# A change to a kernel

A Trainium2 kernel in raw Bass. Each change is traced through the code before it is run; then its result is given, and at the end why.

## The reference

~~~python
import math
import jax, jax.numpy as jnp
from jax import lax
import numpy as np
D_MODEL = 1024
BATCH = 1
SEQ = 512
DEPTH = 2
CHUNK = 64
N_MIXERS = 2
N_A = (DEPTH + 1) // 2
N_B = DEPTH // 2
N_HEADS_A = 16
HEAD_DIM_A = D_MODEL // N_HEADS_A
Q_BLOCK = 128
D_RNN = D_MODEL
N_BLOCKS_B = 8
BLOCK_B = D_RNN // N_BLOCKS_B
CONV_B = 4
LRU_C = 8.0
D_FF = 2816
CONV_F = 3
D_PLE = 256
LN_EPS = 1e-5
ALPHA = (2.0 * DEPTH) ** 0.25
BETA = (8.0 * DEPTH) ** -0.25
kernel_name = "fox_rglru_deepnorm_convffn_hybrid"
def layer_norm(x, g, b):
    xf = x.astype(jnp.float32)
    mu = jnp.mean(xf, axis=-1, keepdims=True)
    xc = xf - mu
    var = jnp.mean(xc * xc, axis=-1, keepdims=True)
    y = xc * lax.rsqrt(var + LN_EPS) * g.astype(jnp.float32) + b.astype(jnp.float32)
    return y.astype(x.dtype)
def causal_dwconv(x, w, b):
    k, c = w.shape
    y = lax.conv_general_dilated(
        x, w[:, None, :].astype(x.dtype), window_strides=(1,), padding=[(k - 1, 0)],
        dimension_numbers=("NWC", "WIO", "NWC"), feature_group_count=c)
    return y + b.astype(x.dtype)
def forgetting_attention(x, w_in, b_f, w_out):
    bsz, s, _ = x.shape
    h, dh = N_HEADS_A, HEAD_DIM_A
    proj = x @ w_in
    q, k, v, fg = jnp.split(proj, [D_MODEL, 2 * D_MODEL, 3 * D_MODEL], axis=-1)
    q = q.reshape(bsz, s, h, dh).transpose(0, 2, 1, 3)
    k = k.reshape(bsz, s, h, dh).transpose(0, 2, 1, 3)
    v = v.reshape(bsz, s, h, dh).transpose(0, 2, 1, 3)
    log_f = jax.nn.log_sigmoid((fg + b_f).astype(jnp.float32))
    c = jnp.cumsum(log_f, axis=1).transpose(0, 2, 1)
    n_blk = s // Q_BLOCK
    qb = q.reshape(bsz, h, n_blk, Q_BLOCK, dh).transpose(2, 0, 1, 3, 4)
    cb = c.reshape(bsz, h, n_blk, Q_BLOCK).transpose(2, 0, 1, 3)
    pos_k = jnp.arange(s)
    scale = 1.0 / math.sqrt(dh)
    def one_block(args):
        q_i, c_i, i = args
        logits = jnp.einsum("bhqd,bhkd->bhqk", q_i, k).astype(jnp.float32) * scale
        logits = logits + c_i[..., None] - c[:, :, None, :]
        pos_q = i * Q_BLOCK + jnp.arange(Q_BLOCK)
        mask = pos_k[None, :] <= pos_q[:, None]
        logits = jnp.where(mask, logits, -jnp.inf)
        probs = jax.nn.softmax(logits, axis=-1)
        return jnp.einsum("bhqk,bhkd->bhqd", probs.astype(v.dtype), v)
    o = lax.map(one_block, (qb, cb, jnp.arange(n_blk)))
    o = o.transpose(1, 0, 3, 2, 4).reshape(bsz, s, D_MODEL)
    return o @ w_out
def rglru_block(x, w_in, conv_w, conv_b, w_a, b_a, w_i, b_i, lam, w_out):
    bsz, s, _ = x.shape
    proj = x @ w_in
    xb, gb = jnp.split(proj, [D_RNN], axis=-1)
    xb = causal_dwconv(xb, conv_w, conv_b)
    xh = xb.reshape(bsz, s, N_BLOCKS_B, BLOCK_B)
    r = jax.nn.sigmoid(jnp.einsum("bsnc,ncd->bsnd", xh, w_a) + b_a).reshape(bsz, s, D_RNN)
    ig = jax.nn.sigmoid(jnp.einsum("bsnc,ncd->bsnd", xh, w_i) + b_i).reshape(bsz, s, D_RNN)
    log_a = -LRU_C * r.astype(jnp.float32) * jax.nn.softplus(-lam.astype(jnp.float32))
    a = jnp.exp(log_a)
    mult = jnp.sqrt(-jnp.expm1(2.0 * log_a))
    u = mult * (ig * xb).astype(jnp.float32)
    def combine(left, right):
        a1, b1 = left
        a2, b2 = right
        return a1 * a2, a2 * b1 + b2
    _, hseq = lax.associative_scan(combine, (a, u), axis=1)
    y = hseq.astype(x.dtype) * jax.nn.gelu(gb)
    return y @ w_out
def conv_ffn(x, w_up, conv_w, conv_b, w_down):
    hdn = x @ w_up
    hdn = causal_dwconv(hdn, conv_w, conv_b)
    val, gate = jnp.split(hdn, [D_FF], axis=-1)
    return (jax.nn.gelu(gate) * val) @ w_down
def setup_inputs(seed: int = 0) -> dict:
    key = jax.random.key(seed)
    ks = jax.random.split(key, 32)
    f32 = jnp.float32
    nrm = lambda k, shape, sc: jax.random.normal(k, shape, f32) * sc
    x = nrm(ks[0], (BATCH, SEQ, D_MODEL), 1.0)
    p = nrm(ks[1], (DEPTH, BATCH, SEQ, D_PLE), 1.0)
    col_scale = jnp.concatenate([
        jnp.ones((2 * D_MODEL,), f32),
        jnp.full((D_MODEL,), BETA, f32),
        jnp.full((N_HEADS_A,), 0.1, f32)])
    a_w_in = nrm(ks[2], (N_A, D_MODEL, 3 * D_MODEL + N_HEADS_A), D_MODEL ** -0.5) * col_scale
    a_b_f = jnp.linspace(1.0, 6.0, N_HEADS_A, dtype=f32)[None, :] + nrm(ks[3], (N_A, N_HEADS_A), 0.1)
    a_w_out = nrm(ks[4], (N_A, D_MODEL, D_MODEL), D_MODEL ** -0.5 * BETA)
    b_w_in = nrm(ks[5], (N_B, D_MODEL, 2 * D_RNN), D_MODEL ** -0.5)
    b_conv_w = nrm(ks[6], (N_B, CONV_B, D_RNN), CONV_B ** -0.5)
    b_conv_b = nrm(ks[7], (N_B, D_RNN), 0.02)
    b_w_a = nrm(ks[8], (N_B, N_BLOCKS_B, BLOCK_B, BLOCK_B), BLOCK_B ** -0.5)
    b_b_a = nrm(ks[9], (N_B, N_BLOCKS_B, BLOCK_B), 0.02)
    b_w_i = nrm(ks[10], (N_B, N_BLOCKS_B, BLOCK_B, BLOCK_B), BLOCK_B ** -0.5)
    b_b_i = nrm(ks[11], (N_B, N_BLOCKS_B, BLOCK_B), 0.02)
    a_pow_c = jax.random.uniform(ks[12], (N_B, D_RNN), f32, 0.9, 0.999)
    a_base = a_pow_c ** (1.0 / LRU_C)
    b_lam = jnp.log(a_base) - jnp.log1p(-a_base)
    b_w_out = nrm(ks[13], (N_B, D_RNN, D_MODEL), D_RNN ** -0.5 * BETA)
    f_w_up = nrm(ks[14], (DEPTH, D_MODEL, 2 * D_FF), D_MODEL ** -0.5)
    f_conv_w = nrm(ks[15], (DEPTH, CONV_F, 2 * D_FF), CONV_F ** -0.5)
    f_conv_b = nrm(ks[16], (DEPTH, 2 * D_FF), 0.02)
    f_w_down = nrm(ks[17], (DEPTH, D_FF, D_MODEL), D_FF ** -0.5 * BETA)
    ln1_g = 1.0 + nrm(ks[18], (DEPTH, D_MODEL), 0.02)
    ln1_b = nrm(ks[19], (DEPTH, D_MODEL), 0.02)
    ln2_g = 1.0 + nrm(ks[20], (DEPTH, D_MODEL), 0.02)
    ln2_b = nrm(ks[21], (DEPTH, D_MODEL), 0.02)
    ple_w = nrm(ks[22], (DEPTH, D_PLE, D_MODEL), D_PLE ** -0.5 * BETA)
    ple_gate_w = nrm(ks[23], (DEPTH, D_MODEL, D_MODEL), D_MODEL ** -0.5)
    ple_gate_b = nrm(ks[24], (DEPTH, D_MODEL), 0.02)
    return {"x": x, "p": p,
            "a_w_in": a_w_in, "a_b_f": a_b_f, "a_w_out": a_w_out,
            "b_w_in": b_w_in, "b_conv_w": b_conv_w, "b_conv_b": b_conv_b,
            "b_w_a": b_w_a, "b_b_a": b_b_a, "b_w_i": b_w_i, "b_b_i": b_b_i,
            "b_lam": b_lam, "b_w_out": b_w_out,
            "f_w_up": f_w_up, "f_conv_w": f_conv_w, "f_conv_b": f_conv_b, "f_w_down": f_w_down,
            "ln1_g": ln1_g, "ln1_b": ln1_b, "ln2_g": ln2_g, "ln2_b": ln2_b,
            "ple_w": ple_w, "ple_gate_w": ple_gate_w, "ple_gate_b": ple_gate_b}
def reference(x, p, a_w_in, a_b_f, a_w_out,
              b_w_in, b_conv_w, b_conv_b, b_w_a, b_b_a, b_w_i, b_b_i, b_lam, b_w_out,
              f_w_up, f_conv_w, f_conv_b, f_w_down,
              ln1_g, ln1_b, ln2_g, ln2_b,
              ple_w, ple_gate_w, ple_gate_b):
    for i in range(DEPTH):
        j = i // N_MIXERS
        if i % N_MIXERS == 0:
            m = forgetting_attention(x, a_w_in[j], a_b_f[j], a_w_out[j])
        else:
            m = rglru_block(x, b_w_in[j], b_conv_w[j], b_conv_b[j], b_w_a[j], b_b_a[j],
                            b_w_i[j], b_b_i[j], b_lam[j], b_w_out[j])
        x = layer_norm(ALPHA * x + m, ln1_g[i], ln1_b[i])
        ff = conv_ffn(x, f_w_up[i], f_conv_w[i], f_conv_b[i], f_w_down[i])
        x = layer_norm(ALPHA * x + ff, ln2_g[i], ln2_b[i])
        gate = jax.nn.sigmoid(x @ ple_gate_w[i] + ple_gate_b[i])
        x = x + gate * (p[i] @ ple_w[i])
    return x
_drawn_inputs = setup_inputs
def setup_inputs(seed=0):
    import zlib
    import numpy as np
    out = dict(_drawn_inputs(seed))
    spreads = {}
    factors = {'b_conv_b': 2.724, 'b_b_a': 64.0, 'b_b_i': 52.981, 'f_conv_b': 6.27, 'ple_gate_b': 8.0}
    for name, (base, spread) in spreads.items():
        noise = np.random.default_rng([zlib.crc32(name.encode()), seed]).standard_normal(out[name].shape)
        drawn = base * np.exp(spread * noise) if base else spread * noise
        out[name] = __import__('jax').numpy.asarray(drawn.astype(out[name].dtype))
    for name, factor in factors.items():
        out[name] = (out[name] * factor).astype(out[name].dtype)
    return out
~~~

## The kernel

This version passes the check below. Parts that the changes do not touch are left out, as marked.

~~~python
from contextlib import ExitStack
import concourse.bass as bass
from concourse import mybir
F32 = mybir.dt.float32
F32R = mybir.dt.float32r
BF16 = mybir.dt.bfloat16
ALU = mybir.AluOpType
ACT = mybir.ActivationFunctionType
AX_X = mybir.AxisListType.X
P = 128
SEQ = 512
D_MODEL = 1024
DEPTH = 2
HEADS = 16
HEAD_DIM = D_MODEL // HEADS
# ... lines 16 to 19 left out
LN_EPS = 1e-5
ALPHA = (2.0 * DEPTH) ** 0.25
KT = D_MODEL // P
FT = D_FF // P
PAIRS = HEADS // 2
QT = SEQ // P
UNIT = KT * P
TOGETHER = 5
OUT_TOGETHER = (5, 7)
SHIFT_TILES = 3
SLOTS = 4
# ... lines 31 to 36 stand in the diff
def _columns():
    at = 0
    for layer in range(DEPTH):
        for name, n in (("ln1_g", KT), ("ln1_b", KT), ("ln2_g", KT), ("ln2_b", KT), ("gate_b", KT),
                        ("conv", 2 * FT * (CONV_F + 1))):
            COLS[name, layer] = at
# ... lines 43 to 47 left out
N_COLS = _columns()
# ... lines 49 to 61 left out
def plan():
    whole = [UNIT]
    down = [8 * P, 7 * P, 7 * P]
# ... lines 65 to 73 left out
        before, at = list(filled), first
# ... lines 75 to 83 left out
def hybrid_trunk_kernel(nc, xT, pT, w_square, w_down, w_forget, b_forget, w_lru, columns, outT):
    phases = plan()
    with ExitStack() as ctx:
        def sem(name):
            return ctx.enter_context(nc.semaphore(name))
# ... lines 89 to 91 left out
        at = [start]
        def place(name, shape, dt, where=None):
            n = 4 if dt != BF16 else 2
            for k in shape[1:]:
                n *= k
            n = (n + 63) // 64 * 64
            where = at if where is None else where
            t = nc.alloc_sbuf_tensor_at(name, shape, dt, offset=where[0])
            where[0] += n
            assert where[0] <= start + size, name
            return t
        x = place("x", [P, KT, SEQ], F32)
        x_hi_at = at[0]
        x_hi = place("x_hi", [P, KT, SEQ], F32R)
# ... lines 106 to 108 left out
        w_lo = place("w_lo", [P, SLOTS, UNIT], F32R)
        cols = place("cols", [P, N_COLS], F32)
        mean_of = place("mean_of", [P, P], F32)
        ident = place("ident", [P, P], F32)
        ident_bf = place("ident_bf", [P, P], BF16)
# ... lines 114 to 126 stand in the diff
        a = [tmp_at]
        p_hi = place("p_hi", [P, 2, SEQ], F32R, a)
        p_lo = place("p_lo", [P, 2, SEQ], F32R, a)
        shared = at[0]
        a = [shared]
# ... lines 132 to 140 left out
        v_tok = place("v_tok", [P, QT, P], F32, a)
        tri = QT * (QT + 1) // 2 * P
# ... lines 143 to 167 left out
        banks = [ctx.enter_context(nc.psum_tensor(f"bank{n}", [P, SEQ], F32)) for n in range(8)]
        c_dram = nc.dram_tensor("forget_rows", (HEADS, SEQ), F32, kind="Internal").ap()
        unit_loaded = [sem(f"unit_loaded{s}") for s in range(SLOTS)]
        unit_split = sem("unit_split")
        unit_used = sem("unit_used")
        inputs_loaded = sem("inputs_loaded")
        consts_set = sem("consts_set")
        x_hi_ready, x_lo_ready = sem("x_hi_ready"), sem("x_lo_ready")
        mix_hi_ready, mix_lo_ready = sem("mix_hi_ready"), sem("mix_lo_ready")
        fg_done, fg_abs, fg_exp, fg_rows = sem("fg_done"), sem("fg_abs"), sem("fg_exp"), sem("fg_rows")
        fg_stored, row_loaded = sem("fg_stored"), sem("row_loaded")
        q_read, kv_read = sem("q_read"), sem("kv_read")
        vt_done, vt_read = sem("vt_done"), sem("vt_read")
        s_done, max_ready, exp_ready, probs_ready = (sem("s_done"), sem("max_ready"), sem("exp_ready"),
                                                     sem("probs_ready"))
# ... lines 183 to 193 stand in the diff
        p_loaded, p_hi_ready, p_lo_ready, gated, emb_added = (
            sem(n) for n in ("p_loaded", "p_hi_ready", "p_lo_ready", "gated", "emb_added"))
        lru_w_loaded = [sem(f"lru_w_loaded{n}") for n in range(2)]
        lam_exp, lam_abs = sem("lam_exp"), sem("lam_abs")
        rg_first, rg_conv, rg_gates, rg_sig, rg_sqrt, rg_gelu, rg_y = (
            sem(n) for n in ("rg_first", "rg_conv", "rg_gates", "rg_sig", "rg_sqrt", "rg_gelu", "rg_y"))
        rg_x_read, rg_g_read, emb_done = sem("rg_x_read"), sem("rg_g_read"), sem("emb_done")
        stored = sem("stored")
# ... lines 202 to 209 left out
        def _(sp):
            sp.dma_start(x[:], xT).then_inc(inputs_loaded, 16)
            sp.dma_start(cols[:], columns).then_inc(inputs_loaded, 16)
# ... lines 213 to 215 left out
            for name, ph in phases.items():
                base = square_first[0]
                n = len(ph.slots)
                with sp.Fori(0, ph.iters) as i:
                    for r, s in enumerate(ph.slots):
                        sp.wait_ge(unit_split, ph.slot_free(i, r))
                        w = ph.widths[r]
                        if name.startswith("down"):
                            c = tail(ph.widths, r)
                            src = w_down[bass.ds(i * (n // 3) + (int(name[-1]) * KT + r // 3), 1), :, c:c + w]
                        else:
                            src = w_square[bass.ds(i * n + (base + r), 1), :, :]
                        sp.dma_start(stage[:, s, 0:w],
                                     src.rearrange("a p n -> (a p) n")).then_inc(unit_loaded[s], 16)
# ... lines 230 to 234 left out
                if not name.startswith("down"):
                    square_first[0] += ph.iters * n
            for m in range(KT):
                sp.wait_ge(emb_added, 4 + KT + m + 1)
                sp.dma_start(outT[m], x[:, m, :]).then_inc(stored, 16)
            sp.wait_ge(stored, 16 * KT)
        @block.gpsimd
        def _(pool):
            pool.sem_inc(unit_split, SLOTS)
# ... lines 244 to 249 stand in the diff
            pool.drain()
            pool.memset(q_ext[HEAD_DIM:HEAD_DIM + 1, :, :], 1.0)
            pool.drain()
            for m in (ident, ident_bf):
                pool.affine_select(out=m[:], in_=m[:], compare_op=ALU.is_equal, fill=0.0, base=0,
# ... lines 255 to 258 left out
            pool.sem_inc(consts_set, 1)
            for ph in phases.values():
                with pool.Fori(0, ph.iters) as i:
                    for r, s in enumerate(ph.slots):
                        w = ph.widths[r]
                        pool.wait_ge(unit_loaded[s], ph.fills(i, r) * 16)
                        pool.wait_ge(unit_used, ph.slot_free(i, r))
                        pool.tensor_tensor(waiter[:], waiter[:], waiter[:], ALU.mult)
# ... lines 267 to 269 left out
                        pool.tensor_tensor(w_lo[:, s, 0:w], stage[:, s, 0:w], w_hi[:, s, 0:w].bitcast(F32),
                                           ALU.subtract).then_inc(unit_split, 1)
        @block.tensor
        def _(pe):
            pe.sem_inc(unit_used, SLOTS)
            def unit_ready(ph, i, r):
                pe.wait_ge(unit_split, ph.done(i, r))
# ... lines 277 to 280 left out
            def whole_tile(ph, i, r, bank, hi, lo, beside={}):
                unit_ready(ph, i, r)
                for k in range(KT):
                    if k - 1 in beside:
                        beside[k - 1]()
                    mm = three(banks[bank][:], ph.slots[r], k * P, hi[:, k, :], lo[:, k, :], k == 0, k == KT - 1)
                mm.then_inc(unit_used, 1)
# ... lines 288 to 299 stand in the diff
                mm = pe.matmul(banks[0][0:HEADS, :], wf[:, k, :], x[:, k, :], start=(k == 0), stop=(k == KT - 1))
            mm.then_inc(fg_done, 1)
            qkv = phases["qkv"]
            S_AT = [(3, 384), (4, 0), (3, 0), (2, 0)]
            def project(j, r, bank, beside={}):
                whole_tile(qkv, j, r, bank, x_hi, x_lo, beside)
            def scores(j, h):
# ... lines 307 to 311 left out
                for t in (3, 2, 0, 1):
                    bank, c = S_AT[t]
                    w = (t + 1) * P
                    pe.matmul(banks[bank][:, c:c + w], q_ext[0:HEAD_DIM + 1, h, t * P:(t + 1) * P],
                              k_ext[0:HEAD_DIM + 1, h, 0:w], start=True, stop=False, skip_group_check=True)
                    mm = pe.matmul(banks[bank][:, c + w - P:c + w], ident_bf[:], mask_bf[:], start=False,
                                   stop=True, skip_group_check=True)
                mm.then_inc(s_done, 1)
            PT_AT = [(5, 0), (6, 0), (5, 0), (5, 256)]
            def turn_probs(j, h, step):
# ... lines 322 to 324 left out
                for kt in ((0,), (1,), (2, 3))[step]:
                    bank, c = PT_AT[kt]
                    for t in range(kt, QT):
                        a0 = (t * (t + 1) // 2 + kt) * P
                        mm = pe.transpose(banks[bank][:, c + (t - kt) * P:c + (t - kt + 1) * P],
                                          probs[:, h, a0:a0 + P], ident[:])
                mm.then_inc(pt_done, 1)
            def sum_values(j, h, tiles):
                if h == 0 and tiles[0] == 0:
                    pe.wait_ge(vt_read, j + 1)
                for kt in tiles:
                    w, c0 = (QT - kt) * P, sum(QT - t for t in range(kt)) * P
                    pe.wait_ge(pt_read, j * 6 + (h * 3 + min(kt, 2) + 2))
                    mm = pe.matmul(banks[7][h * HEAD_DIM:(h + 1) * HEAD_DIM, kt * P:SEQ],
                                   v_tok[:, kt, h * HEAD_DIM:(h + 1) * HEAD_DIM], probs_t[:, c0:c0 + w],
                                   start=(kt == 0), stop=(kt == QT - 1), skip_group_check=True)
                if tiles[-1] == QT - 1:
                    mm.then_inc(pv_done, 1)
            def turn_values(j):
                pe.wait_ge(kv_read, j * 2 + 2)
                pe.wait_ge(o_read, j + 1)
                for t in range(QT):
                    mm = pe.transpose(banks[7][:, t * P:(t + 1) * P], v_chan[:, t * P:(t + 1) * P], ident[:])
                mm.then_inc(vt_done, 1)
            def head(j, h, at):
# ... lines 350 to 352 left out
                beside = {}
# ... lines 354 to 370 left out
            EARLY_OUT = [(k, r) for r in range(3) for k in range(KT - 1)]
            def early_out(r, beside):
                unit_ready(phases["out0"], 0, r)
                for k, _ in EARLY_OUT[:KT - 1]:
# ... lines 375 to 378 left out
                    if k in beside:
                        beside[k]()
            scores(PAIRS - 1, 0)
            pe.wait_ge(kv_read, PAIRS * 2)
            early_out(0, {TURN_AT: lambda: turn_values(PAIRS - 1)})
            scores(PAIRS - 1, 1)
# ... lines 385 to 391 stand in the diff
                    pe.wait_ge(tile_read[name], r + 1)
                steps = [(k, r) for k in range(together) for r in range(4)]
                steps += [(k, r) for r in range(4) for k in range(together, KT)]
                steps = [step for step in steps if step not in started]
                waited = set()
                for k, r in steps:
                    if k == 0 and bank_free is not None:
                        bank_free(r)
                    if k not in waited:
                        waited.add(k)
                        pe.wait_ge(ready, count + k + 1)
                    mm = three(banks[r][:], ph.slots[r], k * P, hi[:, k, :], lo[:, k, :], k == 0, k == KT - 1)
                    if k == KT - 1:
                        mm.then_inc(unit_used, 1)
                if between is not None:
                    between()
# ... lines 408 to 415 stand in the diff
                for part in range(3):
                    r = half * 3 + part
                    unit_ready(ph, i, r)
                    for c in range(ph.widths[r] // P):
                        if k >= FT - 4:
                            pe.wait_ge(h_lo_ready, layer * FT + 2 + k + 1)
                        mm = three(banks[half][:], ph.slots[r], c * P, h_hi[:, k, :], h_lo[:, k, :],
# ... lines 423 to 428 stand in the diff
                        down_tile(name, layer, i, half)
            def ple_tiles(name, layer, a, b):
                ph = phases[name]
                for m in range(a, b):
                    r, c = m // 4, m % 4
                    if c == 0:
                        unit_ready(ph, 0, r)
                    pe.wait_ge(p_lo_ready, (layer + 1) * 2)
                    if m >= 4:
                        pe.wait_ge(tile_read[name], m - 3)
                    for k in range(2):
                        mm = three(banks[2 + m % 4][:], ph.slots[r], (c * 2 + k) * P, p_hi[:, k, :], p_lo[:, k, :],
                                   k == 0, k == 1)
                    mm.then_inc(emb_done, 1)
                    if c == 3:
                        pe.wait_ge(emb_done, layer * KT + m + 1)
                        pe.sem_inc(unit_used, 1)
                if b == KT:
# ... lines 447 to 465 stand in the diff
            rest_of_layer(0)
            rg = phases["rg"]
            pe.sem_inc(rg_gates, 2)
            def rg_gate_products(i, half):
                pe.wait_ge(rg_conv, i * 2 + (half + 1))
# ... lines 471 to 475 left out
            def rg_round(i, first):
                for r in range(4):
# ... lines 478 to 482 left out
                    whole_tile(rg, i, r, r, next_hi, next_lo,
# ... lines 484 to 493 left out
        def _(dve):
            def log1p_twice(q, e, den, q2, acc):
                dve.tensor_scalar(den, e, 2.0, None, ALU.add)
                dve.drain()
                dve.reciprocal(q2, den)
                dve.drain()
                dve.tensor_tensor(q, e, q2, ALU.mult)
                dve.drain()
                dve.tensor_tensor(q2, q, q, ALU.mult)
                dve.drain()
                dve.tensor_scalar(acc, q2, LOG1P_TERMS[-1], None, ALU.mult)
                dve.drain()
                for c in LOG1P_TERMS[-2:0:-1]:
                    dve.scalar_tensor_tensor(acc, acc, c, q2, ALU.add, ALU.mult)
                    dve.drain()
                dve.scalar_tensor_tensor(acc, acc, LOG1P_TERMS[0], q, ALU.add, ALU.mult)
                dve.drain()
            def norm_tile(n, m):
                xm = x[:, m, :]
# ... lines 513 to 533 stand in the diff
                        dve.wait_ge(x_hi_ready, (x_round[0] * KT) + m)
                        dve.tensor_tensor(x_lo[:, m - 1, :], x[:, m - 1, :], x_hi[:, m - 1, :].bitcast(F32),
                                          ALU.subtract).then_inc(x_lo_ready, 1)
                    dve.drain()
                x_round[0] += 1
            x_round = [0]
            def residual_phase(name, n, per_round, units):
                ph = phases[name]
                def residual(i, r, add_from, add_to):
                    dve.wait_ge(unit_used, ph.done(i, (r + 1) * units - 1))
                    xm = x[:, bass.ds(i * per_round + r, 1), :].rearrange("p a n -> p (a n)") \
                        if not isinstance(i, int) else x[:, i * per_round + r, :]
                    dve.scalar_tensor_tensor(xm, xm, ALPHA, banks[r][:], ALU.mult,
                                             ALU.add).then_inc(tile_read[name], 1)
                    dve.drain()
                    if add_from is not None:
                        dve.tensor_tensor(add_to, add_from, xm, ALU.add)
                def add_square(m, first):
                    dve.wait_ge(square_done, n * KT + m + 1)
                    if first:
                        dve.tensor_copy(squares[:], dist[:, 0, :])
                    else:
                        dve.tensor_tensor(squares[:], squares[:], dist[:, m % 2, :], ALU.add)
                    dve.drain()
                tiles = [(m // per_round, m % per_round) for m in range(KT)]
                residual(*tiles[0], None, None)
                residual(*tiles[1], x[:, 0, :], part_total[:])
                residual(*tiles[2], part_total[:], part_total[:])
                dve.drain()
                dve.sem_inc(part_sum, 1)
# ... lines 564 to 579 stand in the diff
                dve.tensor_tensor(x_lo[:, m, :], x[:, m, :], x_hi[:, m, :].bitcast(F32),
                                  ALU.subtract).then_inc(x_lo_ready, 1)
            x_round[0] = 1
            dve.wait_ge(fg_done, 1)
            z, e, r0, r1 = (fg[:, n, :] for n in range(4))
            dve.tensor_scalar(z, banks[0][0:HEADS, :], bf[:, 0:1], None, ALU.add)
            dve.drain()
            dve.scalar_tensor_tensor(e, z, -1.0, z, ALU.mult, ALU.max).then_inc(fg_abs, 1)
            dve.wait_ge(fg_exp, 1)
            log1p_twice(r0, e, r1, r1, total[0:HEADS, :])
            dve.tensor_scalar(z, z, -1.0, 0.0, ALU.mult, ALU.max)
            dve.memset(r0, 1.0)
            dve.drain()
            dve.scalar_tensor_tensor(e, total[0:HEADS, :], 2.0, z, ALU.mult, ALU.add)
            dve.drain()
            dve.tensor_tensor_scan(r1, r0, e, 0.0, ALU.mult, ALU.add).then_inc(fg_rows, 1)
            def queries(j):
# ... lines 597 to 602 left out
                dve.sem_inc(q_read, 1)
# ... lines 604 to 609 left out
            def normalise(j, h):
# ... lines 611 to 618 left out
                dve.sem_inc(probs_ready, 1)
            def mixed(j):
                dve.wait_ge(mix_hi_ready, j + 1)
                lo = mix_lo[:, bass.ds(j, 1), :].rearrange("p a n -> p (a n)")
                hi = mix_hi[:, bass.ds(j, 1), :].rearrange("p a n -> p (a n)")
                dve.tensor_tensor(lo, banks[7][:], hi.bitcast(F32), ALU.subtract)
                dve.drain()
                dve.sem_inc(mix_lo_ready, 1)
                dve.sem_inc(o_read, 1)
            dve.sem_inc(o_read, 1)
# ... lines 629 to 633 left out
            dve.sem_inc(q_read, 1)
# ... lines 635 to 647 left out
            def conv_ffn(layer):
                name = f"up{layer}"
                base = COLS["conv", layer]
                with dve.Fori(0, FT // 2) as i:
                    for half in range(2):
                        for part in (1, 0):
# ... lines 654 to 656 left out
                            dve.wait_ge(conv_first, layer * 2 * FT + i * 4 + (half * 2 + (2 - part)))
# ... lines 658 to 660 left out
                            dve.scalar_tensor_tensor(t[:, 2:SEQ], banks[r][:, 0:SEQ - 2], cols[:, bass.ds(c, 1)],
                                                     t[:, 2:SEQ], ALU.mult, ALU.add).then_inc(conv_done, 1)
# ... lines 663 to 669 left out
                        lo = h_lo[:, bass.ds(i * 2 + half, 1), :].rearrange("p a n -> p (a n)")
                        hi = h_hi[:, bass.ds(i * 2 + half, 1), :].rearrange("p a n -> p (a n)")
# ... lines 672 to 678 left out
            def gate(layer):
                last = layer == DEPTH - 1
                with dve.Fori(0, 2) as i:
                    for r in range(4):
# ... lines 683 to 690 left out
                        if not last:
                            for m in next_tiles(r):
                                dve.wait_ge(x_hi_ready, i * 4 + (x_round[0] * KT + m + 1))
                                dve.tensor_tensor(one(next_lo, i * 4 + m), one(x, i * 4 + m),
                                                  one(next_hi, i * 4 + m).bitcast(F32),
                                                  ALU.subtract).then_inc(x_lo_ready, 1)
                x_round[0] += not last
            def rest_of_layer(layer):
                residual_phase(f"out{layer}", 2 * layer, 4, 1)
                dve.sem_inc(tile_read[f"up{layer}"], 4)
                layer_norm(2 * layer, layer, "ln1_g")
                dve.sem_inc(tile_read[f"down{layer}"], 2)
# ... lines 703 to 712 left out
            dve.tensor_tensor(le, lz, cols[:, c:c + KT], ALU.max).then_inc(lam_abs, 1)
# ... lines 714 to 719 left out
            dve.tensor_scalar(lz, lam4[:, 5, :], -2.0, None, ALU.mult).then_inc(lam_abs, 1)
            dve.sem_inc(h_lo_ready, 2)
            dve.sem_inc(emb_added, 4)
            for layer in range(DEPTH):
                dve.sem_inc(tile_read[f"out{layer}"], 4)
            rest_of_layer(0)
            dve.sem_inc(rg_x_read, 2)
            def rg_convolve(i, half):
# ... lines 728 to 734 left out
                dve.sem_inc(rg_x_read, 1)
                dve.sem_inc(rg_conv, 1)
# ... lines 737 to 747 left out
            def rg_output(i, half):
                dve.wait_ge(rg_gelu, i * 2 + (half + 1))
                dve.tensor_tensor(state[:, half, :], state[:, half, :], gelu_g[:, half, :],
                                  ALU.mult).then_inc(rg_y, 1)
            def rg_low(i, half):
                dve.wait_ge(mix_hi_ready, i * 2 + (half + 1 + KT))
                m = i * 2 + half
                dve.tensor_tensor(one(mix_lo, m), state[:, half, :], one(mix_hi, m).bitcast(F32),
                                  ALU.subtract).then_inc(mix_lo_ready, 1)
# ... lines 757 to 762 left out
        def _(act):
            x_round = [0]
            def norm_squares(n):
                act.wait_ge(shift_done, n + 1)
                act.copy(shift[:], banks[6][:]).then_inc(shift_ready, 1)
                for m in range(KT):
                    act.wait_ge(dist_ready, n * KT + m + 1)
# ... lines 770 to 782 stand in the diff
            for m in range(KT):
                act.copy(x_hi[:, m, :], x[:, m, :]).then_inc(x_hi_ready, 1)
            act.wait_ge(fg_abs, 1)
            act.activation(fg[:, 1, :], fg[:, 1, :], ACT.Exp, scale=-1.0).then_inc(fg_exp, 1)
            act.wait_ge(fg_rows, 1)
            act.dma_start(c_dram, fg[:, 3, :]).then_inc(fg_stored, 16)
            act.wait_ge(fg_stored, 16)
            def keys(j, scored):
# ... lines 791 to 795 left out
                for h in range(2):
                    act.copy(k_ext[0:HEAD_DIM, h, :], banks[1][h * HEAD_DIM:(h + 1) * HEAD_DIM, :])
                act.drain()
                act.sem_inc(kv_read, 1)
            def values(j, turned):
# ... lines 801 to 803 left out
                act.copy(v_chan[:], banks[0][:]).then_inc(kv_read, 1)
            def token_values(j):
                act.wait_ge(vt_done, j + 1)
                act.copy(v_tok[:].rearrange("p t c -> p (t c)"), banks[7][:]).then_inc(vt_read, 1)
            def exponentials(j, h, weighed):
                if weighed:
                    act.wait_ge(pt_done, j * 6 - (3 - h * 3))
                for n, (t, (bank, c)) in enumerate(((3, (2, 0)), (2, (3, 0)), (0, (3, 384)), (1, (4, 0)))):
                    act.wait_ge(max_ready, j * 8 + (h * 4 + max(n + 1, 3 if n in (1, 2) else 0)))
                    a0, w = t * (t + 1) // 2 * P, (t + 1) * P
                    act.activation(probs[:, h, a0:a0 + w], banks[bank][:, c:c + w], ACT.Exp,
                                   bias=stat[:, h, t:t + 1], accum_out=stat[:, h, 4 + t:5 + t])
                    act.drain()
                    act.sem_inc(exp_ready, 1)
            def turned_probs(j, h, weighed):
                for step, (bank, a0, w) in enumerate(((5, 0, 512), (6, 512, 384), (5, 896, 384))):
# ... lines 820 to 822 left out
                    act.copy(probs_t[:, a0:a0 + w], banks[bank][:, 0:w]).then_inc(pt_read, 1)
# ... lines 824 to 838 left out
            act.sem_inc(pt_read, 1)
# ... lines 840 to 845 left out
            def conv_ffn(layer):
                name = f"up{layer}"
                base = COLS["conv", layer]
                with act.Fori(0, FT // 2) as i:
                    for half in range(2):
                        act.wait_ge(unit_used, phases[name].done(i, half * 2 + 1))
                        act.wait_ge(h_lo_ready, i * 2 + (layer * FT + half + 1))
                        for part in (1, 0):
                            r = half * 2 + part
                            c = (i * 4 + r) * (CONV_F + 1) + base
                            act.activation(tmp[:, r, :], banks[r][:], ACT.Identity, bias=cols[:, bass.ds(c + 3, 1)],
                                           scale=cols[:, bass.ds(c + 2, 1)]).then_inc(conv_first, 1)
# ... lines 858 to 863 left out
            def embedding_input(layer):
# ... lines 865 to 868 left out
                for k in range(2):
                    act.copy(p_hi[:, k, :], p_in[:, k, :]).then_inc(p_hi_ready, 1)
            def embedding(layer, a, b):
                for m in range(a, b):
                    act.wait_ge(emb_done, layer * KT + m + 1)
                    act.copy(emb[:, m, :], banks[2 + m % 4][:]).then_inc(tile_read[f"ple{layer}"], 1)
            def gate(layer):
                name = f"gate{layer}"
                with act.Fori(0, 2) as i:
                    for r in range(4):
                        act.wait_ge(unit_used, phases[name].done(i, r))
                        act.wait_ge(emb_added, i * 4 + (layer * KT + r + 1))
                        act.activation(tmp[:, r, :], banks[r][:], ACT.Sigmoid,
                                       bias=cols[:, bass.ds(i * 4 + (COLS["gate_b", layer] + r), 1)])\
                            .then_inc(gated, 1)
                        act.drain()
                        act.sem_inc(tile_read[name], 1)
                        if layer < DEPTH - 1:
                            for m in next_tiles(r):
                                act.wait_ge(emb_added, i * 4 + (4 + layer * KT + m + 1))
                                act.copy(one(next_hi, i * 4 + m), one(x, i * 4 + m)).then_inc(x_hi_ready, 1)
            def rest_of_layer(layer):
                norm_squares(2 * layer)
                layer_norm(2 * layer, layer, "ln1_b")
# ... lines 893 to 901 stand in the diff
            rest_of_layer(0)
            act.wait_ge(lam_abs, 2)
            act.sem_inc(rg_sig, 2)
            act.sem_inc(rg_g_read, 2)
            rg = phases["rg"]
            def col(c):
                return cols[:, c:c + 1] if isinstance(c, int) else cols[:, bass.ds(c, 1)]
            def rg_blocks(i, reused):
                if reused:
                    act.wait_ge(rg_y, i * 2)
                for half in range(2):
                    c = (i * 2 + half) * (CONV_B + 1) + COLS["rg_conv"]
                    act.wait_ge(unit_used, rg.done(i, half))
                    act.activation(conv_x[:, half, :], banks[half][:], ACT.Identity, bias=col(c + CONV_B),
                                   scale=col(c + (CONV_B - 1))).then_inc(rg_first, 1)
                for half in range(2):
                    m = i * 2 + half
                    act.wait_ge(rg_gates, m + 3)
                    act.activation(gate_r[:, half, :], banks[4 + half * 2][:], ACT.Sigmoid,
                                   bias=col(m + COLS["rg_ba"]))
                    act.activation(gate_i[:, half, :], banks[5 + half * 2][:], ACT.Sigmoid,
                                   bias=col(m + COLS["rg_bi"]))
                    act.drain()
                    act.sem_inc(rg_sig, 1)
# ... lines 926 to 930 left out
                for half in range(2):
                    act.activation(half_t[:, half, :], half_t[:, half, :], ACT.Sqrt).then_inc(rg_sqrt, 1)
                for half in range(2):
# ... lines 934 to 936 left out
                    act.sem_inc(rg_g_read, 1)
                for half in range(2):
                    act.wait_ge(rg_y, i * 2 + (half + 1))
                    act.copy(one(mix_hi, i * 2 + half), state[:, half, :]).then_inc(mix_hi_ready, 1)
# ... lines 941 to 949 left out
def kernel(**inputs):
# ... lines 951 to 957 left out
    def rest(layer):
        up = _tiles(g["f_w_up"][layer])
        out = [up[half * FT + j] for j in range(FT) for half in range(2)]
        ple = _tiles(g["ple_w"][layer])
# ... lines 962 to 968 left out
    for layer in range(DEPTH):
# ... lines 970 to 995 left out
~~~

## The check

Each version is built for the chip and then run in the instruction-level simulator with its race detector on. The run must end, and the outputs must be finite and agree with the reference within bounds. A version can fail by a data race, a semaphore race, a deadlock, NaN or inf, wrong values, a read of memory that it has not written, or a refusal by the build. The simulator fills memory that was never written with NaN and refuses most reads of bytes that still belong to an earlier tile. The race detector takes semaphore waits and drains, with what follows from them, as order. Queue order serves between TensorE's matmuls and transposes, except in the row-tile case below; on another engine it does not order a compute instruction's write after an earlier compute instruction's read, whatever the distance. It also counts as data races, when nothing orders them, two engines on one PSUM bank and 32-partition quadrant, reads included; two matmuls from different row tiles of one tiling mode into one bank and quadrant; and two Pool instructions in which different Q7 cores both read or both write the same 16 partitions, the cores being counted from each operand's start partition. A wait on an engine's compute instruction covers its earlier compute instructions. Most reads of SBUF or PSUM bytes last written under another tensor's name are refused, padding included.

## Change 1, to the kernel above

~~~diff
--- before.py
+++ after.py
@@ -31,6 +31,8 @@
 TURN_AT = 2
 FIRST_AT = (1, 1, 4, 5, 6)
 SECOND_AT = (0, 0, 2, 3, 4)
+PARTS_AT = 5
+PLE_AT = (0, 1, 3)
 MASKED = -3.0e38
 LOG1P_TERMS = [1.0 / (2 * n + 1) for n in range(9)]
 COLS = {}
@@ -114,13 +116,14 @@
         mask_bf = place("mask_bf", [P, P], BF16)
         waiter = place("waiter", [P, 1], F32)
         lam4 = place("lam4", [P, 6, KT], F32)
+        less_shift = place("less_shift", [P, 1], F32)
+        norm_stat = place("norm_stat", [P, 2 * QT], F32)
         shift_of = place("shift_of", [P, P], F32)
         part_total = place("part_total", [P, SEQ], F32)
         squares = part_total
         shift = place("shift", [P, SEQ], F32)
         dist = place("dist", [P, 2, SEQ], F32)
         total = place("total", [P, SEQ], F32)
-        spread = total
         tmp_at = at[0]
         tmp = place("tmp", [P, 4, SEQ], F32)
         p_in = place("p_in", [P, 2, SEQ], F32, [x_hi_at])
@@ -183,11 +186,12 @@
         pt_done, pt_read, pv_done = sem("pt_done"), sem("pt_read"), sem("pv_done")
         o_read = sem("o_read")
         tile_read = {n: sem(f"{n}_read") for n in phases if n not in ("qkv", "rg")}
-        sum_ready, mean_done, var_done, var_ready, dev_ready, scaled, part_sum, shift_done = (
-            sem(n) for n in ("sum_ready", "mean_done", "var_done", "var_ready", "dev_ready", "scaled",
-                             "part_sum", "shift_done"))
-        shift_ready = sem("shift_ready")
-        dist_ready, square_done, square_ready = sem("dist_ready"), sem("square_done"), sem("square_ready")
+        part_sum, shift_done, shift_ready, parts_ready, sum_ready, mean_done, var_done, var_ready = (
+            sem(n) for n in ("part_sum", "shift_done", "shift_ready", "parts_ready", "sum_ready", "mean_done",
+                             "var_done", "var_ready"))
+        dev_ready, diag_ready, spread_done, scaled = (
+            sem(n) for n in ("dev_ready", "diag_ready", "spread_done", "scaled"))
+        dist_ready, square_done = sem("dist_ready"), sem("square_done")
         x_ready, conv_first, conv_done, gelu_done, h_ready, h_hi_ready, h_lo_ready = (
             sem(n) for n in ("x_ready", "conv_first", "conv_done", "gelu_done", "h_ready", "h_hi_ready",
                              "h_lo_ready"))
@@ -244,6 +248,7 @@
             pool.memset(waiter[:], 0.0)
             pool.memset(shift_of[:], 1.0 / (SHIFT_TILES * P))
             pool.memset(mean_of[:], 1.0 / D_MODEL)
+            pool.memset(less_shift[:], -1.0 / P)
             pool.memset(ident[:], 1.0)
             pool.memset(ident_bf[:], 1.0)
             pool.memset(mask_bf[:], 0.0)
@@ -288,12 +293,30 @@
             def norm_shift(n):
                 pe.wait_ge(part_sum, n + 1)
                 pe.matmul(banks[6][:], shift_of[:], part_total[:], start=True, stop=True).then_inc(shift_done, 1)
+            def token_sums(c, src, weights, start, stop):
+                for t in range(QT):
+                    mm = pe.matmul(banks[6][:, c + t:c + t + 1], src[:, t * P:(t + 1) * P], weights,
+                                   start=start, stop=stop, skip_group_check=True)
+                return mm
+            def norm_parts(n):
+                pe.wait_ge(parts_ready, n + 1)
+                pe.matmul(banks[7][:], mean_of[:], total[:], start=True, stop=False)
+                token_sums(0, shift, less_shift[:], True, False)
+                token_sums(0, total, mean_of[:, 0:1], False, False)
+                token_sums(QT, squares, mean_of[:, 0:1], True, False)
             def norm_mean(n):
                 pe.wait_ge(sum_ready, n + 1)
-                pe.matmul(banks[7][:], mean_of[:], total[:], start=True, stop=True).then_inc(mean_done, 1)
+                pe.matmul(banks[7][:], mean_of[:], x[:, KT - 1, :], start=False, stop=True).then_inc(mean_done, 1)
+                token_sums(0, x[:, KT - 1, :], mean_of[:, 0:1], False, True)
             def norm_square(n):
-                pe.wait_ge(square_ready, n + 1)
-                pe.matmul(banks[6][:], mean_of[:], squares[:], start=True, stop=True).then_inc(var_done, 1)
+                pe.wait_ge(square_done, (n + 1) * KT)
+                token_sums(QT, dist[:, (KT - 1) % 2, :], mean_of[:, 0:1], False, True).then_inc(var_done, 1)
+            def norm_spread(n):
+                for t in range(QT):
+                    pe.wait_ge(diag_ready, n * QT + t + 1)
+                    mm = pe.matmul(banks[6][:, t * P:(t + 1) * P], mean_of[:], dist[:, 0, t * P:(t + 1) * P],
+                                   start=True, stop=True, skip_group_check=True)
+                mm.then_inc(spread_done, 1)
             pe.wait_ge(inputs_loaded, 64)
             pe.wait_ge(consts_set, 1)
             for k in range(KT):
@@ -385,7 +408,8 @@
             early_out(1, head(PAIRS - 1, 0, FIRST_AT))
             pe.wait_ge(exp_ready, PAIRS * 8)
             early_out(2, head(PAIRS - 1, 1, SECOND_AT))
-            def square_phase(name, hi, lo, ready, count, together, between=None, bank_free=None, started=()):
+            def square_phase(name, hi, lo, ready, count, together, between=None, bank_free=None, started=(),
+                             beside_last={}):
                 ph = phases[name]
                 for r in range(4):
                     unit_ready(ph, 0, r)
@@ -408,8 +432,8 @@
                 with pe.Fori(1, ph.iters) as i:
                     for r in range(4):
                         pe.wait_ge(tile_read[name], i * 4 + (r + 1))
-                        whole_tile(ph, i, r, r, hi, lo)
-            def down_tile(name, layer, i, half):
+                        whole_tile(ph, i, r, r, hi, lo, beside_last if r == 3 else {})
+            def down_tile(name, layer, i, half, beside=None):
                 ph = phases[name]
                 pe.wait_ge(tile_read[name], i * 2 + (half + 1))
                 k = 0
@@ -423,6 +447,8 @@
                                    k == 0, k == FT - 1)
                         k += 1
                     mm.then_inc(unit_used, 1)
+                    if part == 1 and beside is not None:
+                        beside()
             def down_rounds(name, layer, a, b):
                 with pe.Fori(a, b) as i:
                     for half in range(2):
@@ -447,19 +473,25 @@
                     pe.wait_ge(tile_read[name], KT - 2)
             def rest_of_layer(layer):
                 square_phase(f"out{layer}", mix_hi, mix_lo, mix_lo_ready, layer * KT,
-                             OUT_TOGETHER[layer], lambda: norm_shift(2 * layer), rg_bank_free if layer else None, () if layer else EARLY_OUT)
+                             OUT_TOGETHER[layer], lambda: norm_shift(2 * layer), rg_bank_free if layer else None, () if layer else EARLY_OUT,
+                             {PARTS_AT: lambda: norm_parts(2 * layer)})
                 norm_mean(2 * layer)
                 norm_square(2 * layer)
+                norm_spread(2 * layer)
                 square_phase(f"up{layer}", x_hi, x_lo, x_lo_ready, (layer * 3 + 1) * KT, TOGETHER)
                 pe.wait_ge(tile_read[f"up{layer}"], 4 + 2 * FT - 2)
                 down_rounds(f"down{layer}", layer, 0, KT // 4)
                 norm_shift(2 * layer + 1)
-                down_rounds(f"down{layer}", layer, KT // 4, KT // 2)
-                ple_tiles(f"ple{layer}", layer, 0, 1)
+                down_rounds(f"down{layer}", layer, KT // 4, KT // 2 - 1)
+                down_tile(f"down{layer}", layer, KT // 2 - 1, 0)
+                down_tile(f"down{layer}", layer, KT // 2 - 1, 1, lambda: norm_parts(2 * layer + 1))
+                ple_tiles(f"ple{layer}", layer, 0, PLE_AT[0])
                 norm_mean(2 * layer + 1)
-                ple_tiles(f"ple{layer}", layer, 1, 3)
+                ple_tiles(f"ple{layer}", layer, PLE_AT[0], PLE_AT[1])
                 norm_square(2 * layer + 1)
-                ple_tiles(f"ple{layer}", layer, 3, KT)
+                ple_tiles(f"ple{layer}", layer, PLE_AT[1], PLE_AT[2])
+                norm_spread(2 * layer + 1)
+                ple_tiles(f"ple{layer}", layer, PLE_AT[2], KT)
                 square_phase(f"gate{layer}", x_hi, x_lo, x_lo_ready, (layer * 3 + 2) * KT, TOGETHER)
             def rg_bank_free(r):
                 pe.wait_ge((rg_x_read, rg_g_read)[r // 2], KT + 1 + r % 2)
@@ -513,21 +545,26 @@
                 dve.tensor_tensor(dist[:, m % 2, :], xm, shift[:], ALU.subtract).then_inc(dist_ready, 1)
             def layer_norm(n, layer, g):
                 dve.wait_ge(mean_done, n + 1)
-                dve.tensor_tensor(dist[:, 0, :], banks[7][:], shift[:], ALU.subtract)
-                dve.drain()
-                dve.tensor_tensor(dist[:, 0, :], dist[:, 0, :], dist[:, 0, :], ALU.mult)
-                dve.drain()
+                dve.tensor_tensor(x[:, 0, :], x[:, 0, :], banks[7][:], ALU.subtract)
                 dve.wait_ge(var_done, n + 1)
-                dve.tensor_tensor(spread[:], banks[6][:], dist[:, 0, :], ALU.subtract).then_inc(var_ready, 1)
-                dve.tensor_tensor(x[:, 0, :], x[:, 0, :], banks[7][:], ALU.subtract)
+                dve.tensor_copy(norm_stat[:, 0:QT], banks[6][:, 0:QT])
+                dve.drain()
+                dve.tensor_tensor(norm_stat[:, 0:QT], banks[6][:, 0:QT], norm_stat[:, 0:QT], ALU.mult)
+                dve.drain()
+                dve.tensor_tensor(norm_stat[:, QT:2 * QT], banks[6][:, QT:2 * QT], norm_stat[:, 0:QT],
+                                  ALU.subtract).then_inc(var_ready, 1)
                 dve.wait_ge(dev_ready, n + 1)
-                dve.reciprocal(spread[:], spread[:])
-                dve.drain()
+                dve.reciprocal(norm_stat[:, 0:QT], norm_stat[:, QT:2 * QT])
+                dve.drain()
+                for t in range(QT):
+                    dve.tensor_scalar(dist[:, 0, t * P:(t + 1) * P], ident[:], norm_stat[:, t:t + 1],
+                                      float(D_MODEL), ALU.mult, ALU.mult).then_inc(diag_ready, 1)
+                dve.wait_ge(spread_done, n + 1)
                 for m in range(KT + 1):
                     if m < KT:
                         c = COLS[g, layer] + m
-                        dve.scalar_tensor_tensor(x[:, m, :], x[:, m, :], cols[:, c:c + 1], spread[:], ALU.mult,
-                                                 ALU.mult).then_inc(scaled, 1)
+                        dve.scalar_tensor_tensor(x[:, m, :], x[:, m, :], cols[:, c:c + 1], banks[6][:],
+                                                 ALU.mult, ALU.mult).then_inc(scaled, 1)
                     if m < KT - 1:
                         dve.tensor_tensor(x[:, m + 1, :], x[:, m + 1, :], banks[7][:], ALU.subtract)
                     if m > 0:
@@ -564,16 +601,16 @@
                 residual(*tiles[3], part_total[:], total[:])
                 dve.wait_ge(shift_ready, n + 1)
                 for m in range(KT):
-                    if m >= 4:
+                    if m == KT - 1:
+                        add_square(m - 1, False)
+                        dve.sem_inc(parts_ready, 1)
+                        residual(*tiles[m], None, None)
+                        dve.sem_inc(sum_ready, 1)
+                    elif m >= 4:
                         residual(*tiles[m], total[:], total[:])
-                    if m == KT - 1:
-                        dve.drain()
-                        dve.sem_inc(sum_ready, 1)
                     norm_tile(n, m)
-                    if m > 0:
+                    if 0 < m < KT - 1:
                         add_square(m - 1, m == 1)
-                add_square(KT - 1, False)
-                dve.sem_inc(square_ready, 1)
             dve.wait_ge(inputs_loaded, 64)
             for m in range(KT):
                 dve.wait_ge(x_hi_ready, m + 1)
@@ -770,13 +807,14 @@
                     act.activation(dist[:, m % 2, :], dist[:, m % 2, :], ACT.Square).then_inc(square_done, 1)
             def layer_norm(n, layer, b, beside=None):
                 act.wait_ge(var_ready, n + 1)
-                act.activation(spread[:], spread[:], ACT.Sqrt, bias=LN_EPS).then_inc(dev_ready, 1)
+                act.activation(norm_stat[:, QT:2 * QT], norm_stat[:, QT:2 * QT], ACT.Sqrt,
+                               bias=LN_EPS).then_inc(dev_ready, 1)
                 for m in range(KT):
                     c = COLS[b, layer] + m
                     act.wait_ge(scaled, n * KT + m + 1)
-                    act.activation(x[:, m, :], x[:, m, :], ACT.Identity, bias=cols[:, c:c + 1])
-                    act.drain()
-                    act.copy(x_hi[:, m, :], x[:, m, :]).then_inc(x_hi_ready, 1)
+                    act.activation(x_hi[:, m, :], x[:, m, :], ACT.Identity, bias=cols[:, c:c + 1])
+                    act.activation(x[:, m, :], x[:, m, :], ACT.Identity,
+                                   bias=cols[:, c:c + 1]).then_inc(x_hi_ready, 1)
                     if beside is not None and m < KT // 2:
                         beside(m)
             act.wait_ge(inputs_loaded, 64)
@@ -893,9 +931,10 @@
                 conv_ffn(layer)
                 embedding_input(layer)
                 norm_squares(2 * layer + 1)
-                embedding(layer, 0, 4)
+                embedding(layer, 0, PLE_AT[2])
                 act.sem_inc(tile_read[f"gate{layer}"], 4)
-                layer_norm(2 * layer + 1, layer, "ln2_b", lambda m: embedding(layer, KT // 2 + m, KT // 2 + m + 1))
+                layer_norm(2 * layer + 1, layer, "ln2_b",
+                           lambda m: embedding(layer, KT // 2 + m if m else PLE_AT[2], KT // 2 + m + 1))
                 gate(layer)
             act.wait_ge(lam_abs, 1)
             act.activation(lam4[:, 1, :], lam4[:, 1, :], ACT.Exp, scale=-1.0).then_inc(lam_exp, 1)
~~~

### Trace

1. The diff, hunk by hunk.
- Constants `PARTS_AT = 5`, `PLE_AT = (0, 1, 3)`.
- New SBUF tensors `less_shift` [128,1] and `norm_stat` [128,8]; the alias `spread = total` goes.
- Semaphores: `parts_ready`, `diag_ready`, `spread_done` added; `square_ready` removed.
- Pool: `memset(less_shift, -1/128)`.
- PE: `token_sums`, `norm_parts`, `norm_mean`, `norm_square`, `norm_spread`; bank 7 whole, bank 6 columns 0..7 and then whole.
- `square_phase` gains `beside_last`, passed for `r == 3` in the `Fori`; `down_tile` gains `beside` after part 1.
- PE `rest_of_layer`: new calls, last down round unrolled, ple split 0/1/3/8.
- DVE `layer_norm`: statistics per token in `norm_stat`, diagonal in `dist[:, 0, :]`, scale read from `banks[6]`.
- DVE `residual_phase`: tile 7 is no longer added into `total` or `squares`.
- ACT `layer_norm`: Sqrt on `norm_stat[:, 4:8]`; `x_hi` written by its own activation.
- ACT `embedding` split at 3.

2. Intended values. With d = mean - shift per token, column t of bank 6 should hold, on partition p, token t*128+p's value of -shift + sum(total)/1024 + sum(x7)/1024 = d. Column 4+t should hold sum(squares)/1024 + sum(dist7²)/1024. Then var = column(4+t) - column(t)². The matmul `src[:, tP:(t+1)P].T @ weights` gives [128,1], so the shapes agree, and all operands are fp32 in SBUF.

3. Do the accumulation groups in bank 6 survive each other? The Trainium skill ("PSUM — Partial Sum Buffer") states that a matmul with `first_mm` clears the written-bits of the whole 2 KiB bank on every quadrant it writes. A matmul without it adds where the bit is set and overwrites where it is clear. It warns that two open groups in one bank and quadrant cannot both use `first_mm`, and that no error is raised. Every output here spans 128 partitions, so all four quadrants. `token_sums` passes `start=start` to each of its four matmuls, with `skip_group_check=True`. Matmuls complete in program order.
- `token_sums(0, shift, less_shift, True, False)`: t=0 clears, writes column 0, bits {0}. t=1 clears, bits {1}. t=2 gives {2}, t=3 gives {3}. Columns 0..3 hold -shift.
- `token_sums(0, total, ..., False, False)`: columns 0, 1, 2 have clear bits and are overwritten with sum(total)/1024, losing -shift. Column 3 adds. Bits {0,1,2,3}.
- `token_sums(QT, squares, ..., True, False)`: each of columns 4..7 clears the bank; bits end as {7}.
- `norm_mean`: `token_sums(0, x[:, 7, :], ..., False, True)`: columns 0..3 are all clear and are overwritten with sum(x7)/1024.
- `norm_square`: columns 4, 5, 6 are clear and are overwritten with sum(dist7²)/1024. Column 7 adds and is right.
For tokens 0..383 the second moment then covers 128 of 1024 channels, about one eighth of its true size. The scale factor is about sqrt(8) = 2.8 times too large. This holds on every schedule, at n = 0 already.

4. Does the Sqrt argument go negative? For t in 0..2, let A = sum over 128 channels of (x-shift)²/1024 and B = sum(x7)/1024. With tile mean m7 and tile variance v7: A = (v7 + (m7-shift)²)/8, B² = m7²/64. At n = 0, x is 1.41 times a unit normal plus a small mixer term: v7 near 2, A near 0.25, m7 near 0.13, B² near 0.0003. A - B² < 0 needs |m7| above 2.8 standard deviations of the tile. Later norms see larger inputs, but tile means stay small against tile spread. The values stay finite, and the scan keeps a in (0,1). For t = 3, column 7 is the full moment and the difference is positive. NaN is not expected from this fault.

5. Bank 7: `norm_parts` opens with `start=True, stop=False` on `total`; `norm_mean` closes with `x[:, 7, :]`. Between them the printed matmuls go to banks 3 (or 1) and 6. `ple_tiles(0, PLE_AT[0])` is an empty range. The mean in bank 7 is complete. In the out phase `Fori(1, ph.iters)` has one trip for 8 tiles at 4 per round, so `norm_parts` runs once.

6. Deadlock at `parts_ready`? PE waits inside tile 7 of the out phase, at k = 6, after tiles 4..6 have incremented `unit_used`. DVE needs residuals 0..6 and `square_done >= n*8+7`. ACT squares tile 6 after `dist_ready >= n*8+7`, given by `norm_tile(n, 6)`. None of this needs tile 7. In the down phase the wait follows part 1 of tile 7, and tile 6 is finished by then. `shift_done` comes from `norm_shift`, earlier on PE. No cycle forms.

7. Order around `parts_ready`. `add_square(6)` ends in `dve.drain()`, then `sem_inc`, so the writes of `total` and `squares` precede PE's reads. ACT's read of bank 6 in `act.copy(shift, banks[6])` precedes `shift_ready`, which DVE waits on before `parts_ready`; PE's bank 6 writes follow it. `residual(*tiles[7], None, None)` drains before `sum_ready`. `add_square` is called for 0..5 in the loop and 6 in the branch, and `dist[:, 1, :]` of tile 7 is read by PE after `square_done >= (n+1)*8`. The rewrite of `dist[:, 1, :]` at m = 7 follows `add_square(5)` and its drain.

8. Does `x[:, 0, :] -= banks[7]` after `mean_done` alone clash? PE is then writing bank 6, not 7. ACT's last read of `x[:, 0, :]` lies before the residual phase. PE reads only `x[:, 7, :]`, and DVE rewrites that after `spread_done`. DVE reads bank 6 after `var_done`, which rides on the last `token_sums` matmul. Each DVE instruction has one PSUM tensor input.

9. Diagonal and spread. `dist[:, 0, :]` is rewritten after `dev_ready`; its last readers are ACT's square of tile 6 and `add_square(6)`, both ordered earlier through waits and drains. `norm_spread` waits `diag_ready >= n*4+t+1`; drains and `var_ready` to `dev_ready` put DVE's bank 6 reads first. Its four `start=True` matmuls each overwrite their own 128 columns, nothing accumulates, and mean_of times 1024·diag gives the factor on every partition. The next `norm_shift` into bank 6 waits `part_sum`, after a drain.

10. ACT pair: the first activation reads `x[:, m, :]` and writes `x_hi`; the next writes `x[:, m, :]` in place, with no drain between. Queue order does not order a write after an earlier read on ScalarE. Both follow `act.wait_ge(scaled, n*8+m+1)`, but no wait or drain separates them; the old code had `act.drain()` between its pair. The read of the first and the write of the second cover the same bytes. This is an unordered write after read, met at n = 0, m = 0.

11. Ple: ACT copies tiles 0..2 before `layer_norm`, then 3 and 4 at m = 0, and 5, 6, 7 at m = 1..3. PE issues tiles 0..2 before `norm_spread` with no `tile_read` wait; tile 4 waits on tile 0's read. Counts reach 8 with no cycle.

12. Weighing. Two faults are certain. Step 3 gives finite wrong values, seen only at the final comparison. Step 10 is a write after read on `x[:, 0, :]` that the detector meets in the first layer norm, before outputs exist. The forecast is a data race, with wrong values behind it.

Verdict before the run: it fails with a data race (chance of passing: 2 in 100).

### Result

The version gave wrong values.

~~~text
output 0 (1, 512, 1024): relative error 1.826e+00 (under 2e-2 is asked for); farthest at (0, 292, 85): 12.77074909210205 for 1.8048697710037231
~~~

## Trying a fix

Step 3 found it: repeated `start=True` in bank 6 drops partial sums. The farthest error, 12.77 against 1.80 at token 292, lies among its tokens 0..383. One clear must open all eight columns. Step 10's undrained read-then-write pair on `x[:, m, :]` is ordered too.

~~~diff
--- before.py
+++ after.py
@@ -297,5 +297,5 @@
                 for t in range(QT):
                     mm = pe.matmul(banks[6][:, c + t:c + t + 1], src[:, t * P:(t + 1) * P], weights,
-                                   start=start, stop=stop, skip_group_check=True)
+                                   start=start and t == 0, stop=stop, skip_group_check=True)
                 return mm
             def norm_parts(n):
@@ -304,5 +304,5 @@
                 token_sums(0, shift, less_shift[:], True, False)
                 token_sums(0, total, mean_of[:, 0:1], False, False)
-                token_sums(QT, squares, mean_of[:, 0:1], True, False)
+                token_sums(QT, squares, mean_of[:, 0:1], False, False)
             def norm_mean(n):
                 pe.wait_ge(sum_ready, n + 1)
@@ -814,4 +814,5 @@
                     act.wait_ge(scaled, n * KT + m + 1)
                     act.activation(x_hi[:, m, :], x[:, m, :], ACT.Identity, bias=cols[:, c:c + 1])
+                    act.drain()
                     act.activation(x[:, m, :], x[:, m, :], ACT.Identity,
                                    bias=cols[:, c:c + 1]).then_inc(x_hi_ready, 1)
~~~

Column 0's first matmul clears the bank. Columns 1 to 7 then overwrite at their first write, and every later sum adds, so both moments cover all 1024 channels. No matmul is added and semaphore counts stay. The added drain orders the ScalarE pair without a new wait. The remaining risk is rounding in the difference of moments, or a race in a left-out line that the wrong values hid. Both look small. Chance of passing: 90 in 100.

The patched version passed the check.

The pass confirms the two flag edits together; the patched version was not run on a chip. Each group now keeps its earlier sums. "One clear must open all eight columns" is too strong: zeroing them on VectorE and using no `start=True` there would also serve. The `act.drain()` was not tested alone. The failing run had already reported no race on that pair, so the drain is more order than the check asked for. No other place to mend shows.

## Why change 1 failed

The deciding rule is in the Trainium skill ("PSUM — Partial Sum Buffer"): a first-in-group matmul clears the written-bits of the whole bank on the quadrants it writes, and a later accumulating matmul overwrites where the bit is clear. Before the change each layer-norm result in `banks[6]` was one full-width matmul with `start=True, stop=True`, so it had no earlier sum to lose. That page records the overwrite as measured on trn2 with no error raised, so a chip would be harmed too.

The trace in hindsight. Step 3 found the real fault, and its bit sets recount correctly. Step 10 declared "This is an unordered write after read, met at n = 0, m = 0", and step 12 counted it among "Two faults are certain". The run of the failing version reached the final comparison with no race reported, though its two activations had no drain between them.

Step 10 assumed that the check's sentence on writes after reads covers this pair, and there sentence and result disagree. One possible reason is that the writer works in place and itself reads the same `x[:, m, :]` bytes. No run shown tested that separately, and step 10 never weighed it. The printed code left the race possible; it did not make it as certain as the arithmetic fault.

Step 4 treated t = 3 only for sign. Its variance is also slightly off, because column 3 had lost its earlier sums.

To carry over. When a change packs several narrow accumulation groups into one PSUM bank, list the written-bits after every matmul, and check that no matmul with `start=True` is issued in a quadrant of that bank while another group there has still to add to its sum, including inside helper loops. Results that are whole after one matmul may each carry it, as in `norm_spread`. A same-engine pair whose second instruction updates in place what the first only read was not reported as a race here, so it should not outrank a certain arithmetic fault.
